# A change to a kernel

A Trainium2 kernel in raw Bass. Each change is traced through the code before it is run; then its result is given, and at the end why.

## The inputs

From the reference program:

~~~python
D_MODEL = 1024
BATCH = 1
SEQ = 256
DEPTH = 4
CTX_LEN = 256
GRID_W = 64
N_MIXERS = 4
QBLOCK = 128
ROPE_THETA = 10000.0
NORM_EPS = 1e-6
LN_EPS = 1e-5
N_MOD = 6
A_HEADS = 16
A_KV_HEADS = 4
A_HEAD_DIM = 64
B_HEADS = 8
B_HEAD_DIM = 64
C_HEADS = 4
C_KEY_DIM = D_MODEL // 2
C_VAL_DIM = D_MODEL
C_GATE_RANK = 16
C_GATE_NORMALIZER = 16.0
C_CHUNK = 64
D_HEADS = 16
D_HEAD_DIM = 64
WIN_R = 8
WIN_C = 16
FF_DIM = 2816
CONV_W = 3
DEEPNORM_ALPHA = (2 * DEPTH) ** 0.25
DEEPNORM_BETA = (8 * DEPTH) ** -0.25
kernel_name = "hybrid_diffusion_interleaved_block"
~~~

The reference program's inputs, by name, type and shape:

~~~text
x: float32 [1, 256, 1024]
c: float32 [1, 1024]
ctx: float32 [1, 256, 1024]
c_ctx: float32 [1024]
mod_w: float32 [4, 1024, 6144]
mod_b: float32 [4, 6144]
ln1_g: float32 [4, 1024]
ln1_b: float32 [4, 1024]
ffn_w_up: float32 [4, 1024, 5632]
ffn_conv_w: float32 [4, 3, 5632]
ffn_conv_b: float32 [4, 5632]
ffn_w_down: float32 [4, 2816, 1024]
ln2_g: float32 [4, 1024]
ln2_b: float32 [4, 1024]
a_w_qkv: float32 [1, 1024, 1536]
a_q_norm: float32 [1, 64]
a_k_norm: float32 [1, 64]
a_w_o: float32 [1, 1024, 1024]
b_w_qkv: float32 [1, 1024, 3072]
b_lambda_q1: float32 [1, 64]
b_lambda_k1: float32 [1, 64]
b_lambda_q2: float32 [1, 64]
b_lambda_k2: float32 [1, 64]
b_subln: float32 [1, 128]
b_w_o: float32 [1, 1024, 1024]
c_w_in: float32 [1, 1024, 3104]
c_w_gate_fwd: float32 [1, 16, 512]
c_b_gate_fwd: float32 [1, 512]
c_w_gate_bwd: float32 [1, 16, 512]
c_b_gate_bwd: float32 [1, 512]
c_norm: float32 [1, 256]
c_w_o: float32 [1, 1024, 1024]
d_w_qkv: float32 [1, 1024, 3072]
d_rpb: float32 [1, 16, 15, 31]
d_w_o: float32 [1, 1024, 1024]
~~~

## The kernel

This version passes the check below. Parts that the changes do not touch are left out, as marked.

~~~python
import math
from contextlib import ExitStack
import numpy as np
import concourse.bass as bass
import concourse.mybir as mybir
f32, f32r = mybir.dt.float32, mybir.dt.float32r
ACT, ALU = mybir.ActivationFunctionType, mybir.AluOpType
AX = mybir.AxisListType.X
P = 128
D, DEPTH = 1024, 4
CTX, LAT = 256, 256
T = CTX + LAT
DT = D // P
# ... lines 14 to 17 left out
A_HEADS, A_KV, B_HEADS, C_HEADS, D_HEADS, HD = 16, 4, 8, 4, 16, 64
# ... lines 19 to 22 left out
SCALE = HD ** -0.5
LAM_INIT = 0.8 - 0.6 * math.exp(-0.3 * 1)
R_MODB, R_LN1G, R_LN1B, R_LN2G, R_LN2B, R_CB, R_CW = 0, 48, 56, 64, 72, 80, 124
R_LAYER = 256
K_ID, K_SWAP, K_ONES, K_HEAD, K_COS, K_SIN, K_EPS = 0, 128, 256, 384, 512, 768, 1024
K_N = 1032
SLOTS = 4
AHEAD = SLOTS - 1
PREMOD = 2
SLAB = 1024
NB = 512
# ... lines 34 to 68 left out
    def up(self, ins, by=1):
# ... lines 70 to 135 left out
def build_program(nc, a, layers=DEPTH, probe=None):
    slabs, freed, start = make_plan(layers)
    n_slabs = len(slabs)
    ctx = ExitStack()
    with ctx:
# ... lines 141 to 146 left out
        xn = place("xn", [P, DT, T])
# ... lines 148 to 154 left out
        prm = place("prm", [P, DEPTH * R_LAYER])
# ... lines 156 to 163 left out
        cond = place("cond", [P, 2, DT])
        cond4 = place("cond4", [P, DT, 4], f32r)
        small = place("small", [P, 32])
# ... lines 167 to 181 left out
        tok = place("tok", [P, 4, D], at=at)
        rows = place("rows", [P, 8, P], at=at)
# ... lines 184 to 225 left out
        bank = [nc.alloc_psum_tensor(f"bank{b}", [P, NB], f32) for b in range(8)]
        LN_SUM, LN_SQ, MOD_ACC, MOD_T = bank[4], bank[5], bank[6], bank[7]
        def sem(name):
            return ctx.enter_context(nc.semaphore(name))
# ... lines 230 to 232 left out
        s_cst, s_cond, s_tok, s_rows, s_small, s_bias_in = (sem(n) for n in (
            "consts_in", "cond_in", "tokens_in", "rows_in", "small_in", "bias_in"))
        s_cond_t, s_cond_a, s_cond_v, s_rows_t, s_rows_v, s_tok_t = (sem(n) for n in (
# ... lines 236 to 238 left out
        s_y, s_sum, s_sqd, s_qsum, s_stats, s_mean, s_var, s_rstd, s_cen, s_xn = (sem(n) for n in (
# ... lines 240 to 246 left out
        s_lam_p, s_lam_d, s_lam_e, s_gains = (sem(n) for n in (
# ... lines 248 to 261 left out
        ident, swap, ones, heads = (cst[:, c:c + P] for c in (K_ID, K_SWAP, K_ONES, K_HEAD))
# ... lines 263 to 277 left out
        def src(s):
            kind = s[0]
            if kind == "mod":
                _, i, g, q = s
                return a["mod_w"][i, 2 * q * P:(2 * q + 2) * P, g * NB:(g + 1) * NB].rearrange("(k p) c -> p k c", p=P), 2
# ... lines 283 to 318 left out
        def _(sp):
            sp.dma_start(cst[:], a["k_const"]).then_inc(s_cst, 16)
            sp.dma_start(cond_row[0:DT, :], a["c_ctx"].rearrange("(k p) -> k p", p=P)).then_inc(s_cond, 16)
            sp.dma_start(cond_row[DT:2 * DT, :], a["c"][0].rearrange("(k p) -> k p", p=P)).then_inc(s_cond, 16)
            def load(n):
                source, nk = src(slabs[n])
                if n >= SLOTS:
                    sp.wait_ge(s_hi, n - SLOTS + 1)
                    sp.wait_ge(s_lo, n - SLOTS + 1)
                dst = raw[n % SLOTS][:, 0:width(slabs[n])].rearrange("p (k c) -> p k c", k=nk)
# ... lines 329 to 334 stand in the diff
                    n += 1
                    continue
                i = rolled[0]
                per = 8 if i + 1 < layers else 4
                with sp.Fori(0, FT // 2) as it:
                    for c in range(per):
                        s = slabs[n + c]
                        sp.wait_ge(s_hi, n + c - SLOTS + 1 + per * it)
                        sp.wait_ge(s_lo, n + c - SLOTS + 1 + per * it)
                        if s[0] == "up":
                            source = a["ffn_w_up"][i, :, bass.ds(s[2] + 2 * P * it, P)]
                        else:
                            source = a["mod_w"][i + 1, 2 * s[3] * P:(2 * s[3] + 2) * P, bass.ds(NB * s[2] + NB * it, NB)]
                        nk = 8 if s[0] == "up" else 2
                        sp.dma_start(raw[(n + c) % SLOTS][:].rearrange("p (k c) -> p k c", k=nk),
                                     source.rearrange("(k p) c -> p k c", p=P)).then_inc(loaded[(n + c) % SLOTS], 16)
                n += per * (FT // 2)
            sp.wait_ge(s_outv, 4)
            sp.dma_start(a["out"][0].rearrange("(t p) d -> p t d", p=P), out_tok[:]).then_inc(s_out, 16)
            sp.wait_ge(s_out, 16)
        @block.scalar
# ... lines 356 to 364 stand in the diff
                slot = n % SLOTS
                act.wait_ge(loaded[slot], 16 * (n // SLOTS + 1) + 16 * (per // SLOTS) * it)
                if n >= SLOTS:
                    act.wait_ge(s_used, n - SLOTS + 1 + per * it)
                w = SLAB if per else width(slabs[n])
                nc.scalar.activation(whi[slot][:, 0:w], raw[slot][:, 0:w], ACT.Copy).then_inc(s_hi, 1)
            def make_h(st, c):
                cf = coef[st % 2]
                for k in range(DT):
                    act.wait_ge(s_xn, DT * st + k + 1)
# ... lines 375 to 378 left out
                    for s, cc in segs(c):
                        ins = nc.scalar.activation(res_t[k % 2][:, cc], xn[:, k, cc], ACT.Identity,
# ... lines 381 to 384 left out
            def residual(st, n, fg, per, c):
                i = st // 2
                def square(dt):
# ... lines 388 to 390 left out
                    nc.scalar.activation((sq if dt else acc_q)[:, c], xn[:, dt, c], ACT.Square).then_inc(s_sqd, 1)
                if st % 2:
                    nc.scalar.preload_act_table_set("natural_log_exp_and_others")
                for dt in range(DT):
                    for q in range(per):
                        split(n + q + AHEAD)
# ... lines 397 to 408 left out
                    for m in mods_after("wo", dt) if st == 0 else ():
                        split(n + AHEAD)
                        n += 1
                square(DT - 1)
                if st % 2 == 0 and i + 1 < layers:
                    for q in range(PREMOD):
                        split(n + q + AHEAD)
# ... lines 416 to 418 left out
                nc.scalar.activation(rstd[:, c], rstd[:, c], ACT.Exp, scale=-0.5).then_inc(s_rstd, 1)
# ... lines 420 to 423 left out
            def qkv_norm_rope(n, fg):
                S = att[0]
                def roots(ft):
# ... lines 427 to 429 left out
                    root(rsa[ft % 2][:], bank[4][:], 1.0 / HD).then_inc(S["rs_ready"], 1)
# ... lines 431 to 453 left out
            def qkv_plain(i, n, fg):
                S = att[i]
                for ft in range(16):
# ... lines 457 to 463 left out
                    nc.scalar.activation(dst, source, ACT.Identity,
                                         scale=SCALE if ft < 8 else 1.0).then_inc(s_free["act"], 1)
                for q in range(8):
                    split(n + 16 + q + AHEAD)
            def attention(i):
# ... lines 469 to 478 left out
                for u in range(len(U) + 6):
# ... lines 480 to 506 left out
                    if w >= 0 and w % per_o == per_o - 1:
# ... lines 508 to 510 left out
                        if i == 1:
                            nc.scalar.activation(sqb[:], bank[6 + o % 2][:], ACT.Square).then_inc(S["squared_h"], 1)
                            act.wait_ge(S["ss_full"], o + 1)
                            root(rsb[:], bank[5][:], 1.0 / (2 * HD)).then_inc(S["rs_ready"], 1)
# ... lines 515 to 521 left out
            def gate(S, u):
                b = 16 + C_HEADS * (u % 2) + u // 2
                act.wait_ge(S["gate_full"], u + 1)
                if u:
                    act.wait_ge(S["cum"], u)
                step.up(nc.scalar.activation(soft[:], bank[7][:], ACT.Abs, bias=small[:, b:b + 1]))
                act.wait_ge(s_act, step.n)
                step.up(nc.scalar.activation(soft[:], soft[:], ACT.Exp, scale=-1.0))
                act.wait_ge(s_act, step.n)
                nc.scalar.activation(soft[:], soft[:], ACT.Ln, bias=one).then_inc(S["gate_soft"], 1)
# ... lines 532 to 558 left out
            def qkv_gla(n, fg):
# ... lines 560 to 574 left out
                for g in range(4):
                    split(n + 16 + 2 * g + AHEAD)
                    if g == 0:
                        gate(S, 0)
                        gate(S, 1)
                    elif g < 3:
                        decays(g - 1, 0, (8, 4)[g - 1])
                    split(n + 16 + 2 * g + 1 + AHEAD)
            def gla():
# ... lines 584 to 606 left out
                for w in range(C_ITEMS):
                    if gates_at(w):
                        gate(S, gates_at(w))
# ... lines 610 to 619 left out
                    if w % 4 == 3:
                        head_squares(w // 4)
                head_root(C_HEADS - 1)
                head_hi(C_HEADS - 1)
            for n in range(AHEAD):
                split(n)
            act.wait_ge(s_lam_d, 1)
            nc.scalar.activation(small[:, 11:13], bank[5][:, 0:2], ACT.Exp).then_inc(s_lam_e, 1)
            act.wait_ge(s_cond_t, 1)
            nc.scalar.activation(cond[:].rearrange("p s k -> p (s k)"), bank[4][:, 0:16], ACT.Silu).then_inc(s_cond_a, 1)
            act.wait_ge(s_cond_a, 1)
            for s in range(2):
                ins = nc.scalar.activation(cond4[:, :, 2 * s], cond[:, s, :], ACT.Copy)
            ins.then_inc(s_cond_a, 1)
            for n in range(16):
                split(n + AHEAD)
            for i in range(layers):
                st = 2 * i
                nc.scalar.preload_act_table_set("natural_log_exp_and_others")
                make_h(st, cols(i, "head"))
                n, fg = start["qkv", i]
                if i == 0:
# ... lines 642 to 665 left out
                def two_tiles(it, first=False):
                    for u in range(2):
                        for k in range(2):
                            at_slab = n + per // 2 * u + k
                            split(at_slab + AHEAD, it, per)
                            act.wait_ge(s_used, at_slab + 1 + per * it)
                            tile = FT * k + u + 2 * it
                            nc.scalar.activation(
                                conv[k][u][:, c], bank[2 * u + k][:, c], ACT.Identity,
                                bias=prm[:, bass.ds(R_LAYER * i + R_CB + tile, 1)],
                                scale=prm[:, bass.ds(R_LAYER * i + R_CW + 2 * FT + tile, 1)]).then_inc(s_tap1, 1)
# ... lines 677 to 681 left out
                        for q in range(2 if per == 8 else 0):
                            split(n + 4 * u + 2 + q + AHEAD, it, per)
# ... lines 684 to 687 left out
                for q in range(PREMOD if per == 8 else 0):
                    split(start["postmod", i][0] + q + AHEAD)
                n, fg = start["down", i]
                residual(st + 1, n, fg, 3, c)
            for k in range(DT):
                act.wait_ge(s_xn, DT * 2 * layers + k + 1)
# ... lines 694 to 697 left out
        def _(dve):
            step = Count(s_dve)
            def link(ins):
                step.up(ins)
                dve.wait_ge(s_dve, step.n)
            def split(n, it=0, per=0):
                if n >= n_slabs:
                    return
                slot = n % SLOTS
                dve.wait_ge(s_hi, n + 1 + per * it)
                w = SLAB if per else width(slabs[n])
                nc.vector.tensor_tensor(wlo[slot][:, 0:w], raw[slot][:, 0:w], whi[slot][:, 0:w].bitcast(f32),
                                        ALU.subtract).then_inc(s_lo, 1)
# ... lines 711 to 715 left out
            def mod_evacuate(i, c0, c1, turned):
                dve.wait_ge(s_mod_t, turned)
                v = MOD_T[:, 0:N_MOD * DT * 2].rearrange("p (c s) -> p c s", s=2)
                for s in range(2):
                    ins = nc.vector.tensor_tensor(modT[i % 2][:, c0:c1, s], v[:, c0:c1, s],
                                                  prm[:, R_LAYER * i + c0:R_LAYER * i + c1], ALU.add)
                ins.then_inc(s_mod_in, 1)
# ... lines 723 to 736 left out
            def scale_xn(st, k, c):
# ... lines 738 to 740 left out
                nc.vector.tensor_tensor(xn[:, k, c], xn[:, k, c], rstd[:, c], ALU.mult).then_inc(s_xn, 1)
            def make_h(st, c):
                if st:
                    scale_xn(st, 0, c)
                for k in range(DT):
# ... lines 746 to 748 left out
                    nc.vector.tensor_tensor(h_lo[:, k, c], res_t[k % 2][:, c], h_hi[:, k, c].bitcast(f32),
                                            ALU.subtract).then_inc(s_hlo, 1)
            def residual(st, n, fg, per, c):
# ... lines 752 to 756 left out
                for dt in range(DT):
# ... lines 758 to 761 left out
                    nc.vector.scalar_tensor_tensor(xn[:, dt, c], xn[:, dt, c], coef[st % 2][:, 4, dt:dt + 1],
                                                   res_t[dt % 2][:, c], ALU.mult, ALU.add).then_inc(s_y, 1)
                    if dt >= 2:
                        add_square(dt - 1)
                    for m in mods_after("wo", dt) if st == 0 else ():
                        split(n + AHEAD)
# ... lines 768 to 770 left out
                if st == 0:
                    mod_evacuate(0, 36, 48, 12)
                add_square(DT - 1)
                if st % 2 == 0 and st // 2 + 1 < layers:
                    for q in range(PREMOD):
                        split(n + q + AHEAD)
                dve.wait_ge(s_stats, st + 1)
                nc.vector.tensor_scalar(mean[:, c], LN_SUM[:, c], 1.0 / D, None, ALU.mult).then_inc(s_mean, 1)
                dve.wait_ge(s_mean, st + 1)
                link(nc.vector.scalar_tensor_tensor(acc_s[:, c], mean[:, c], -1.0, mean[:, c], ALU.mult, ALU.mult))
                link(nc.vector.scalar_tensor_tensor(acc_q[:, c], LN_SQ[:, c], 1.0 / D, acc_s[:, c], ALU.mult, ALU.add))
                nc.vector.tensor_scalar(acc_q[:, c], acc_q[:, c], 0.0, LN_EPS, ALU.max, ALU.add).then_inc(s_var, 1)
            def v_out(n, fg, groups):
                for g in range(groups):
                    for q in range(2):
                        split(n + 2 * g + q + AHEAD)
# ... lines 787 to 793 left out
            def rope(S, ft, ps, tmp):
# ... lines 795 to 797 left out
                nc.vector.tensor_tensor(tmp[:], ps, sin, ALU.mult)
                link(nc.vector.tensor_tensor(qk[:, ft, CTX:T], qk[:, ft, CTX:T], cos, ALU.mult))
                nc.vector.tensor_tensor(qk[:, ft, CTX:T], qk[:, ft, CTX:T], tmp[:], ALU.add).then_inc(S["qk_ready"], 1)
            def qkv_norm_rope(n, fg):
                S = att[0]
                def norm(ft):
                    dve.wait_ge(S["rs_ready"], ft + 1)
                    nc.vector.scalar_tensor_tensor(qk[:, ft, :], bank[(fg + ft) % 4][:],
                                                   small[:, 14:15] if ft < 8 else small[:, 1:2],
                                                   rsa[ft % 2][:], ALU.mult, ALU.mult).then_inc(s_free["dve"], 1)
                for ft in range(10):
                    split(n + AHEAD)
# ... lines 810 to 813 left out
                        rope(S, ft - 2, bank[5][:, 0:LAT], rope_t)
                    for m in mods_after("qkv", ft):
                        split(n + AHEAD)
                        n += 1
# ... lines 818 to 827 stand in the diff
                    split(n + ft + AHEAD)
                    if i == 1 and ft >= 1:
                        rope(S, ft - 1, bank[4 + (ft - 1) % 2][:, 0:LAT], rope_b)
                if i == 1:
                    rope(S, 15, bank[5][:, 0:LAT], rope_b)
                v_out(n + 16, fg + 16, 4)
            def attention(i):
# ... lines 835 to 848 left out
                for u in range(len(U) + 6):
# ... lines 850 to 865 left out
                    if 0 <= w < len(U):
# ... lines 867 to 870 left out
                        link(ins)
                        r1 = stat[:, 4, w:w + 1]
                        if maps == 1:
                            nc.vector.tensor_scalar(p1[w % 3][:, 0:nk], p1[w % 3][:, 0:nk], r1, None,
                                                    ALU.mult).then_inc(S["p_ready"], 1)
                        else:
                            nc.vector.tensor_scalar(p1[w % 3][:, 0:nk], p1[w % 3][:, 0:nk], r1, None, ALU.mult)
                            link(nc.vector.tensor_tensor(stat[:, 5, w:w + 1], stat[:, 5, w:w + 1], small[:, 13:14],
                                                         ALU.mult))
                            nc.vector.scalar_tensor_tensor(p1[w % 3][:, 0:nk], p2[w % 3][:, 0:nk],
                                                           stat[:, 5, w:w + 1], p1[w % 3][:, 0:nk],
                                                           ALU.mult, ALU.add).then_inc(S["p_ready"], 1)
                    w = u - 5
                    if w >= 0 and w % per_o == per_o - 1:
                        o = w // per_o
                        c = slice(CTX, T) if i == 3 else slice(0, T)
                        if i == 1:
# ... lines 888 to 890 left out
                            nc.vector.scalar_tensor_tensor(o32[:], bank[6 + o % 2][:], small[:, 15:16], rsb[:],
                                                           ALU.mult, ALU.mult).then_inc(S["o_normed"], 1)
# ... lines 893 to 897 left out
                        nc.vector.tensor_tensor(lo, source, hi, ALU.subtract).then_inc(S["o_lo"], 1)
            def gate(S, u):
                b = 16 + C_HEADS * (u % 2) + u // 2
                dve.wait_ge(S["gate_soft"], u + 1)
                if u:
                    dve.wait_ge(S["cum"], u)
                nc.vector.tensor_scalar(gate_min[:], bank[7][:], small[:, b:b + 1], 0.0, ALU.add,
                                        ALU.min).then_inc(S["gate_min"], 1)
# ... lines 906 to 918 left out
            def query(w, l):
# ... lines 920 to 923 left out
                if l < LEVELS:
# ... lines 925 to 927 left out
                    nc.vector.tensor_tensor(half(dst, l, not bwd), half(qk[:, hd, cw], l, not bwd),
                                            half(rel[j % REL][:], l, not bwd), ALU.mult).then_inc(S["q_dec"], 1)
                else:
                    if w >= 2:
                        dve.wait_ge(S["o_full"], 2 * w - 2)
                    nc.vector.tensor_tensor(q_dec[w % 2][:], qk[:, hd, cw], start_dec[w % 2][:],
                                            ALU.mult).then_inc(S["q_dec"], 1)
# ... lines 935 to 937 left out
            def qkv_gla(n, fg):
                S = att[2]
                for ft in range(16):
                    split(n + ft + AHEAD)
                    if ft == 5:
                        dve.wait_ge(S["z_hi"], 1)
                        nc.vector.tensor_tensor(z_lo[:], z_raw[:], z_hi[:].bitcast(f32), ALU.subtract).then_inc(S["z_lo"], 1)
# ... lines 945 to 958 left out
            def gla():
# ... lines 960 to 974 left out
                def next_state(c):
# ... lines 976 to 981 left out
                    else:
                        dve.wait_ge(S["state"], states(c) - 1)
                        end = ci.start if bwd else ci.stop - 1
                        nc.vector.scalar_tensor_tensor(state[c % 4 % 2][:], state[(c % 4 - 1) % 2][:],
                                                       start_dec[c // 2 % 2][:, end:end + 1], bank[7][:, 0:C_HV],
                                                       ALU.mult, ALU.add).then_inc(S["state"], 1)
# ... lines 988 to 992 left out
                def head_gated(hd):
                    dve.wait_ge(S["rs_ready"], hd + 1)
                    for v in range(2):
                        nc.vector.scalar_tensor_tensor(o_head[v][:], o_head[v][:], small[:, 3 + v:4 + v], rstd[:],
                                                       ALU.mult, ALU.mult).then_inc(S["o_normed"], 1)
                    for v in range(2):
                        dve.wait_ge(S["o_normed"], 2 * hd + v + 1)
                        nc.vector.tensor_tensor(o_head[v][:], o_head[v][:], qk[:, 8 + 2 * hd + v, :],
                                                ALU.mult).then_inc(S["o_gated"], 1)
                def head_lo(hd):
                    for v in range(2):
                        dve.wait_ge(S["o_hi"], 2 * hd + v + 1)
                        nc.vector.tensor_tensor(h_lo[:, 2 * hd + v, :], o_head[v][:],
                                                h_hi[:, 2 * hd + v, :].bitcast(f32), ALU.subtract).then_inc(S["o_lo"], 1)
                for w in range(C_ITEMS):
                    add_levels(2 * w)
                    if gates_at(w):
                        gate(S, gates_at(w))
# ... lines 1011 to 1022 left out
                        head_lo(w // 4 - 1)
                    if w % 4 == 3:
                        head_copy(w // 4)
                head_gated(C_HEADS - 1)
# ... lines 1027 to 1032 stand in the diff
            nc.vector.tensor_tensor(small[0:HD, 10:11], small[0:HD, 7:8], small[0:HD, 8:9], ALU.mult).then_inc(s_lam_p, 1)
            nc.vector.tensor_scalar(small[:, 14:15], small[:, 0:1], SCALE, None, ALU.mult)
            link(nc.vector.tensor_scalar(small[:, 15:16], small[:, 2:3], 1.0 - LAM_INIT, None, ALU.mult))
# ... lines 1036 to 1059 stand in the diff
                coefficients(st, mod_events(i, 0))
                make_h(st, cols(i, "head"))
                n, fg = start["qkv", i]
                if i == 0:
# ... lines 1064 to 1077 left out
                def round_rest(j, u):
                    dve.wait_ge(s_ghi, FT * i + 1 + j)
                    nc.vector.tensor_tensor(g_lo[:, bass.ds(j, 1), c], g32[u][:, c].unsqueeze(1),
                                            g_hi[:, bass.ds(j, 1), c].bitcast(f32), ALU.subtract).then_inc(s_glo, 1)
                def two_tiles(it, first=False):
                    for u in range(2):
                        for k in range(2):
                            at_slab = n + per // 2 * u + k
                            split(at_slab + AHEAD, it, per)
# ... lines 1087 to 1096 left out
                            nc.vector.scalar_tensor_tensor(dst[:, :, 1:LAT], ps[:, :, 0:LAT - 1], prm[:, bass.ds(w, 1)],
                                                           dst[:, :, 1:LAT], ALU.mult, ALU.add).then_inc(s_tap2, 1)
                            dve.wait_ge(s_tap2, 2 * FT * i + group + 1 + 4 * it)
                            nc.vector.scalar_tensor_tensor(dst[:, :, 0:LAT - 1], ps[:, :, 1:LAT],
                                                           prm[:, bass.ds(4 * FT + w, 1)],
                                                           dst[:, :, 0:LAT - 1], ALU.mult, ALU.add).then_inc(s_free["dve"], 1)
                            if k == 0 and not (first and u == 0):
                                round_rest(2 * it - 1 + u, 1 - u)
                        if per == 8:
                            for q in range(2):
                                split(n + 4 * u + 2 + q + AHEAD, it, per)
# ... lines 1108 to 1121 left out
            for q in range(4):
                dve.wait_ge(s_outt, q + 1)
                nc.vector.tensor_copy(out_tok[:, q // 2, NB * (q % 2):NB * (q % 2) + NB], bank[q][:]).then_inc(s_outv, 1)
        @block.gpsimd
        def _(pool):
            def residual(st, c):
                for dt in range(DT):
                    pool.wait_ge(s_y, DT * st + dt + 1)
                    if dt == 0:
                        nc.gpsimd.tensor_copy(acc_s[:, c], xn[:, 0, c]).then_inc(s_sum, 1)
                    else:
                        pool.wait_ge(s_sum, DT * st + dt)
                        nc.gpsimd.tensor_tensor(acc_s[:, c], acc_s[:, c], xn[:, dt, c], ALU.add).then_inc(s_sum, 1)
                pool.wait_ge(s_mean, st + 1)
                for k in range(DT):
                    nc.gpsimd.tensor_tensor(xn[:, k, c], xn[:, k, c], mean[:, c], ALU.subtract).then_inc(s_cen, 1)
            def gla():
# ... lines 1139 to 1146 left out
                def relative(w, l):
# ... lines 1148 to 1158 left out
                    nc.gpsimd.tensor_tensor(rel[j % REL][:].rearrange("p (n s) -> p n s", s=n2), v,
                                            v[:, :, ref:ref + 1].broadcast_to([P, 2 * CH // n2, n2]),
                                            ALU.subtract).then_inc(S["rel"], 1)
                for l in range(REL_AHEAD):
                    relative(0, l)
                for w in range(C_ITEMS):
                    hd, bwd, cw = item_of(w)
                    for l in range(8):
# ... lines 1167 to 1170 left out
                        if l < LEVELS:
# ... lines 1172 to 1174 left out
                            nc.gpsimd.tensor_tensor(half(dst, l, bwd), half(qk[:, 4 + hd, cw], l, bwd),
                                                    half(rel[j % REL][:], l, bwd), ALU.mult).then_inc(S["k_dec"], 1)
                        else:
                            if w >= 2:
                                pool.wait_ge(S["turned"], states(2 * w - 3))
                            nc.gpsimd.tensor_tensor(k_end[w % 2][:], qk[:, 4 + hd, cw], rel[j % REL][:],
                                                    ALU.mult).then_inc(S["k_dec"], 1)
            for i in range(layers):
# ... lines 1183 to 1192 left out
                with pool.Fori(0, FT // 2) as it:
                    for u in range(2):
                        pool.wait_ge(s_silu, FT * i + u + 1 + 2 * it)
                        pool.wait_ge(s_free["dve"], freed[fg][1] + 2 * u + 1 + 4 * it)
                        nc.gpsimd.tensor_tensor(g32[u][:, c], conv[0][u][:, c], conv[1][u][:, c],
                                                ALU.mult).then_inc(s_gmul, 1)
                residual(2 * i + 1, c)
        @block.tensor
        def _(pe):
            mm = nc.tensor.matmul
            def three(out, w_hi, w_lo, x_hi, x_lo, first, last, moving_w=False):
                for n, (w, x) in enumerate(((w_hi, x_hi), (w_hi, x_lo), (w_lo, x_hi))):
                    l, r = (x, w) if moving_w else (w, x)
                    ins = mm(out, l, r, start=first and n == 0, stop=last and n == 2)
# ... lines 1207 to 1234 left out
            def mod_slab(n, group, q, it=0, per=0):
# ... lines 1236 to 1239 left out
                for k in range(2):
                    for part, w in enumerate((whi, wlo)):
                        ins = mm(MOD_ACC[0:4, :], cond4[:, 2 * q + k, :], w[slot][:, NB * k:NB * k + NB],
                                 start=q == 0 and k == 0 and part == 0, stop=q == 3 and k == 1 and part == 1)
                ins.then_inc(s_used, 1)
            def mod_turn(group, it=0):
# ... lines 1246 to 1251 left out
                for b in range(4):
                    ins = mm(MOD_T[:, bass.ds(8 * g + 2 * b + 8 * it, 2)], mod_row[:, b * P:(b + 1) * P], sel,
                             start=True, stop=True)
                ins.then_inc(s_mod_t, 1)
            def stats(st, c):
                pe.wait_ge(s_sum, DT * (st + 1))
# ... lines 1258 to 1269 stand in the diff
                        for k in range(DT):
                            slot, wc = (n + k // 4) % SLOTS, slice(256 * (k % 4), 256 * (k % 4) + 256)
                            tc = slice(tt * P, tt * P + P)
                            ins = three(out, whi[slot][:, wc], wlo[slot][:, wc], h_hi[:, k, tc], h_lo[:, k, tc],
                                        k == 0, k == DT - 1, moving_w=True)
                            if tt == 3 and k % 4 == 3:
                                ins.then_inc(s_used, 1)
                    n, fg = n + 2, fg + 2
            def swapped(S, ft, ps):
                mm(ps, swap, qk[:, ft, CTX:T], start=True, stop=True).then_inc(S["swapped"], 1)
            def qkv_norm_rope(n, fg):
                S = att[0]
                def squares(ft):
# ... lines 1283 to 1285 left out
                    mm(bank[4][:], heads, sqa[ft % 2][:], start=True, stop=True).then_inc(S["ss_full"], 1)
                def turn(ft):
                    pe.wait_ge(s_free["dve"], freed[fg + ft][1])
                    if ft:
                        pe.wait_ge(S["qk_ready"], ft)
                    swapped(S, ft, bank[5][:, 0:LAT])
                for ft in range(10):
# ... lines 1293 to 1297 left out
                    if ft >= 2:
                        turn(ft - 2)
                    for m in mods_after("qkv", ft):
                        if m % 4 == 0 and m:
                            mod_turn(3 + m // 4)
# ... lines 1303 to 1311 stand in the diff
                    c = slice(CTX, T) if i == 3 and ft < 8 else slice(0, T)
                    group_free(fg + ft)
                    if ft == 1:
                        project_pair(n, (bank[fg % 4], bank[(fg + 1) % 4]), h_hi, h_lo, c, (s_hlo, 2 * i * DT))
                    elif ft:
                        project(n + ft, bank[(fg + ft) % 4], h_hi, h_lo, c)
                    if i == 1 and ft:
                        turn(S, ft - 1, fg)
                if i == 1:
                    turn(S, 15, fg)
                v_project(n + 16, fg + 16, 4)
            def turn(S, ft, fg):
                pe.wait_ge(s_free["act"], freed[fg + ft][1])
                if ft >= 2:
                    pe.wait_ge(S["qk_ready"], ft - 1)
                swapped(S, ft, bank[4 + ft % 2][:, 0:LAT])
            def attention(i):
# ... lines 1329 to 1341 left out
                def score(u):
# ... lines 1343 to 1350 left out
                    for m in range(maps):
                        if i == 1:
                            r, qt, b = slice(HD * m, HD * m + HD), hd, bank[(2 * u + m) % 4]
                            keys = qk[r, 8 + hd, 0:nk]
                        else:
                            r, qt, b = slice(HD * (hd % 2), HD * (hd % 2) + HD), hd // 2, bank[u % 4]
                            keys = kd[r, hd // (A_HEADS // A_KV), 0:nk] if i == 0 else qk[r, 8 + qt, 0:nk]
                        mm(b[:, 0:nk], qk[r, qt, q0:q0 + P], keys, start=True, stop=True).then_inc(S["score_full"], 1)
                for u in range(-1, len(U) + 6):
                    w = u - 6
                    if i == 1 and w >= 0 and w % per_o == per_o - 1:
                        o = w // per_o
                        pe.wait_ge(S["squared_h"], o + 1)
                        mm(bank[5][:], ones, sqb[:], start=True, stop=True).then_inc(S["ss_full"], 1)
# ... lines 1365 to 1367 left out
                    if 0 <= w < len(U):
# ... lines 1369 to 1373 left out
                        for kt in range(2 if U[w][1] == 0 else 4):
                            ins = nc.tensor.transpose(pb[:, kt * P:kt * P + P], p1[w % 3][:, kt * P:kt * P + P], ident)
# ... lines 1376 to 1378 left out
                    if u >= 4 and u % 2 == 0 and u - 4 < len(U):
# ... lines 1380 to 1385 left out
                        if i == 1:
                            out, vc = bank[6 + o % 2][:, CTX * s:CTX * s + 256], slice(2 * HD * hd, 2 * HD * hd + 2 * HD)
                        else:
                            r0 = HD * (hd % 2)
                            vh = hd // (A_HEADS // A_KV) if i == 0 else hd
                            out, vc = bank[6 + o % 2][r0:r0 + HD, CTX * s:CTX * s + 256], slice(HD * vh, HD * vh + HD)
                        kts = 2 if s == 0 else 4
                        for kt in range(kts):
                            ins = mm(out, v_tok[:, kt, vc], pt[p % 2][:, kt, :], start=kt == 0, stop=kt == kts - 1)
                        ins.then_inc(S["pv_full"], 1)
            def gate(S, u):
                if u:
                    pe.wait_ge(S["gate_soft"], u)
                    pe.wait_ge(S["gate_min"], u)
                if u >= 2:
                    pe.wait_ge(S["state"], states(4 * u - 7))
                rows_u = slice(32 * (u % 2), 32 * (u % 2) + C_RANK)
                mm(bank[7][:], w_gate[rows_u, CH * (u // 2):CH * (u // 2) + CH], zT[rows_u, :],
                   start=True, stop=True).then_inc(S["gate_full"], 1)
            def qkv_gla(n, fg):
                S = att[2]
                for ft in range(16):
# ... lines 1408 to 1412 left out
                    if ft == 11:
                        pe.wait_ge(S["z_lo"], 1)
                        for k in range(DT):
                            ins = three(bank[4][0:64, :], z_hi[:, k, :], z_lo[:, k, :], h_hi[:, k, :], h_lo[:, k, :],
                                        k == 0, k == DT - 1)
# ... lines 1418 to 1424 stand in the diff
                    hd, bwd, p, ci, cs = chunk_of(c)
                    w = c // 2
                    pe.wait_ge(S["q_dec"], 8 * w + LEVELS)
# ... lines 1428 to 1432 left out
                    for l in range(3):
                        n = CH >> l
                        for b in range(0, CH, n):
                            v = slice(ci.start + b, ci.start + b + n)
                            mm(out[b:b + n, b:b + n], ks[w % 2][:, l, v], qs[w % 2][:, l, v], start=l == 0, stop=l == 2,
                               skip_group_check=True)
                    for l in range(3, 8):
                        plane = l - 2
                        out = bank[2 * (c % 2) + plane // 4][:, CH * (plane % 4):CH * (plane % 4) + CH]
                        if l < LEVELS:
                            ins = mm(out, ks[w % 2][:, l, ci], qs[w % 2][:, l, ci], start=True, stop=True)
                        else:
                            ins = mm(out, qk[:, 4 + hd, cs], qk[:, hd, cs], start=True, stop=True)
                    ins.then_inc(S["score_full"], 1)
                def turn_keys(c):
                    hd, bwd, p, ci, cs = chunk_of(c)
                    w = c // 2
                    if c % 4 < 3:
# ... lines 1451 to 1455 left out
                        nc.tensor.transpose(bank[6][:, 0:CH], k_end[w % 2][:, ci], ident).then_inc(S["turned"], 1)
                def chunk(c):
# ... lines 1458 to 1467 left out
                    for v in range(2):
                        vc = slice(CH * v, CH * v + CH)
                        ins = mm(bank[4 + v][:, cs], vals[:, vc], scores[:], start=c % 8 == 0,
                                 stop=c % 8 == 7 and c % 4 == 0, skip_group_check=True)
                        if c % 4:
                            ins = mm(bank[4 + v][:, cs], state[(c % 4 - 1) % 2][:, vc], q_dec[w % 2][:, ci], start=False,
                                     stop=c % 8 == 7, skip_group_check=True)
                    ins.then_inc(S["o_full"], 1)
                    if c % 4 < 3:
# ... lines 1477 to 1482 left out
                        mm(bank[7][:, 0:C_HV], k_endT[:], vals, start=True, stop=True).then_inc(S["update_full"], 1)
                def squares_sum(hd, c):
                    pe.wait_ge(S["squared"], hd + 1)
                    pe.wait_ge(S["k_endT"], states(c))
                    for v in range(2):
                        ins = mm(bank[6][:], ones, sq_head[v][:], start=v == 0, stop=v == 1)
# ... lines 1489 to 1493 left out
                for c in range(n_chunks):
                    if c % 2 == 0 and gates_at(c // 2):
                        gate(S, gates_at(c // 2))
# ... lines 1497 to 1502 left out
                squares_sum(C_HEADS - 1, n_chunks - 1)
            pe.wait_ge(s_cst, 16)
            pe.wait_ge(s_cond, 32)
            nc.tensor.transpose(bank[4][:, 0:16], cond_row[:], ident[0:16, 0:16]).then_inc(s_cond_t, 1)
            pe.wait_ge(s_small, 16)
# ... lines 1508 to 1529 stand in the diff
                n, fg = start["qkv", i]
                if i == 0:
                    qkv_norm_rope(n, fg)
                elif i == 2:
# ... lines 1534 to 1594 left out
def kernel(**inputs):
# ... lines 1596 to 1611 left out
    small = zeros((32, P), _np.float32)
    small[0], small[1] = _np.tile(data.pop("a_q_norm")[0], 2), _np.tile(data.pop("a_k_norm")[0], 2)
# ... lines 1614 to 1628 left out
~~~

## The check

Each version is built for the chip and then run in the instruction-level simulator with its race detector on. The run must end, and the outputs must be finite and agree with the reference within bounds. A version can fail by a data race, a semaphore race, a deadlock, NaN or inf, wrong values, a read of memory that it has not written, or a refusal by the build. The simulator fills memory that was never written with NaN and refuses most reads of bytes that still belong to an earlier tile. The race detector takes semaphore waits and drains, with what follows from them, as order. Queue order serves between TensorE's matmuls and transposes, except in the row-tile case below; on another engine it does not order a compute instruction's write after an earlier compute instruction's read, whatever the distance. It also counts as data races, when nothing orders them, two engines on one PSUM bank and 32-partition quadrant, reads included; two matmuls from different row tiles of one tiling mode into one bank and quadrant; and two Pool instructions in which different Q7 cores both read or both write the same 16 partitions, the cores being counted from each operand's start partition. A wait on an engine's compute instruction covers its earlier compute instructions. Most reads of SBUF or PSUM bytes last written under another tensor's name are refused, padding included.

## Change 1, to the kernel above

~~~diff
--- before.py
+++ after.py
@@ -329,6 +329,12 @@
                 sp.dma_start(dst, source).then_inc(loaded[n % SLOTS], 16)
             n = 0
             while n < n_slabs:
+                if n == 4:
+                    sp.dma_start(rows[:], a["rows"].rearrange("(r p) d -> p r d", p=P)).then_inc(s_rows, 16)
+                if n == 6:
+                    sp.dma_start(tok[:, 0:2, :], a["ctx"][0].rearrange("(t p) d -> p t d", p=P)).then_inc(s_tok, 16)
+                if n == 8:
+                    sp.dma_start(tok[:, 2:4, :], a["x"][0].rearrange("(t p) d -> p t d", p=P)).then_inc(s_tok, 16)
                 rolled = [i for i in range(layers) if start["up", i][0] == n]
                 if not rolled:
                     load(n)
@@ -356,9 +362,6 @@
         def _(act):
             step = Count(s_act)
             act.dma_start(small_row[:], a["small"]).then_inc(s_small, 16)
-            act.dma_start(rows[:], a["rows"].rearrange("(r p) d -> p r d", p=P)).then_inc(s_rows, 16)
-            act.dma_start(tok[:, 0:2, :], a["ctx"][0].rearrange("(t p) d -> p t d", p=P)).then_inc(s_tok, 16)
-            act.dma_start(tok[:, 2:4, :], a["x"][0].rearrange("(t p) d -> p t d", p=P)).then_inc(s_tok, 16)
             def split(n, it=0, per=0):
                 if n >= n_slabs:
                     return
@@ -818,10 +821,10 @@
                         if m % 4 == 3:
                             mod_row_copy(4 + m // 4, n - 1)
                 norm(9)
-                mod_evacuate(0, 16, 36, 9)
                 rope(S, 8, bank[5][:, 0:LAT], rope_t)
                 rope(S, 9, bank[5][:, 0:LAT], rope_t)
                 v_out(n, fg + 10, 1)
+                mod_evacuate(0, 16, 36, 9)
             def qkv_plain(i, n, fg):
                 S = att[i]
                 for ft in range(16):
@@ -1027,6 +1030,13 @@
                 head_lo(C_HEADS - 1)
             nc.vector.memset(unit_gb[:, 0, :], 1.0)
             link(nc.vector.memset(unit_gb[:, 1, :], 0.0))
+            for n in range(AHEAD):
+                split(n)
+            dve.wait_ge(s_cond_a, 2)
+            for s in range(2):
+                ins = nc.vector.tensor_tensor(cond4[:, :, 2 * s + 1], cond[:, s, :],
+                                              cond4[:, :, 2 * s].bitcast(f32), ALU.subtract)
+            ins.then_inc(s_cond_v, 1)
             dve.wait_ge(s_cond_t, 2)
             link(nc.vector.tensor_copy(small[:], bank[5][:, 0:32]))
             nc.vector.tensor_tensor(small[0:HD, 9:10], small[0:HD, 5:6], small[0:HD, 6:7], ALU.mult)
@@ -1036,24 +1046,19 @@
             dve.wait_ge(s_lam_e, 1)
             link(nc.vector.tensor_tensor(small[:, 13:14], small[:, 12:13], small[:, 11:12], ALU.subtract))
             link(nc.vector.tensor_scalar(small[:, 13:14], small[:, 13:14], LAM_INIT, None, ALU.subtract))
-            for n in range(AHEAD):
-                split(n)
-            dve.wait_ge(s_cond_a, 2)
-            for s in range(2):
-                ins = nc.vector.tensor_tensor(cond4[:, :, 2 * s + 1], cond[:, s, :],
-                                              cond4[:, :, 2 * s].bitcast(f32), ALU.subtract)
-            ins.then_inc(s_cond_v, 1)
-            for b in range(2):
-                dve.wait_ge(s_rows_t, b + 1)
-                nc.vector.tensor_copy(prm[:, NB * b:NB * b + NB], bank[2 + b][:]).then_inc(s_rows_v, 1)
-            dve.wait_ge(s_rows_v, 2)
-            for k in range(DT):
-                dve.wait_ge(s_tok_t, k + 1)
-                nc.vector.tensor_copy(xn[:, k, :], bank[k % 2][:]).then_inc(s_xn, 1)
             for g in range(4):
                 for q in range(4):
                     split(4 * g + q + AHEAD)
                 mod_row_copy(g, 4 * g + 3)
+                if g == 0:
+                    for b in range(2):
+                        dve.wait_ge(s_rows_t, b + 1)
+                        nc.vector.tensor_copy(prm[:, NB * b:NB * b + NB], bank[2 + b][:]).then_inc(s_rows_v, 1)
+                if g in (1, 2):
+                    for k in range(4 * g - 4, 4 * g):
+                        dve.wait_ge(s_tok_t, k + 1)
+                        nc.vector.tensor_copy(xn[:, k, :], bank[k % 2][:]).then_inc(s_xn, 1)
+            dve.wait_ge(s_rows_v, 2)
             mod_evacuate(0, 0, 16, 4)
             for i in range(layers):
                 st = 2 * i
@@ -1258,12 +1263,12 @@
                 mm(LN_SUM[:, c], ones, acc_s[:, c], start=True, stop=True)
                 pe.wait_ge(s_qsum, 7 * (st + 1))
                 mm(LN_SQ[:, c], ones, acc_q[:, c], start=True, stop=True).then_inc(s_stats, 1)
-            def v_project(n, fg, groups, between=None):
+            def v_project(n, fg, groups, between={}):
                 for g in range(groups):
                     split_ready(n + 1)
                     for tt in range(4):
-                        if between and g == 0 and tt == 2:
-                            between()
+                        if g == 0 and tt in between:
+                            between[tt]()
                         if tt % 2 == 0:
                             group_free(fg + tt // 2)
                         out = bank[(fg + tt // 2) % 4][:, 256 * (tt % 2):256 * (tt % 2) + 256]
@@ -1303,9 +1308,8 @@
                         mod_slab(n, 4 + m // 4, m % 4)
                         n += 1
                 squares(9)
+                v_project(n, fg + 10, 1, between={1: lambda: turn(8), 3: lambda: turn(9)})
                 mod_turn(8)
-                turn(8)
-                v_project(n, fg + 10, 1, between=lambda: turn(9))
             def qkv_plain(i, n, fg):
                 S = att[i]
                 for ft in range(16):
@@ -1418,7 +1422,7 @@
                         ins.then_inc(S["z_full"], 1)
                 pe.wait_ge(S["z_copied"], 1)
                 gate(S, 0)
-                v_project(n + 16, fg + 16, 4, between=lambda: gate(S, 1))
+                v_project(n + 16, fg + 16, 4, between={2: lambda: gate(S, 1)})
             def gla():
                 S = att[2]
                 def levels(c):
@@ -1508,22 +1512,24 @@
             nc.tensor.transpose(bank[5][:, 0:32], small_row[:], ident[0:32, 0:32]).then_inc(s_cond_t, 1)
             pe.wait_ge(s_lam_p, 1)
             mm(bank[5][:, 0:2], ones[0:HD, :], small[0:HD, 9:11], start=True, stop=True).then_inc(s_lam_d, 1)
-            pe.wait_ge(s_rows, 16)
-            for b in range(2):
-                for r in range(4):
-                    ins = nc.tensor.transpose(bank[2 + b][:, r * P:r * P + P], rows[:, 4 * b + r, :], ident)
-                ins.then_inc(s_rows_t, 1)
-            pe.wait_ge(s_tok, 32)
-            for k in range(DT):
-                if k >= 2:
-                    pe.wait_ge(s_xn, k - 1)
-                for tt in range(4):
-                    ins = nc.tensor.transpose(bank[k % 2][:, tt * P:tt * P + P], tok[:, tt, k * P:k * P + P], ident)
-                ins.then_inc(s_tok_t, 1)
             pe.wait_ge(s_cond_v, 1)
             for g in range(4):
                 for q in range(4):
                     mod_slab(4 * g + q, g, q)
+                if g == 0:
+                    pe.wait_ge(s_rows, 16)
+                    for b in range(2):
+                        for r in range(4):
+                            ins = nc.tensor.transpose(bank[2 + b][:, r * P:r * P + P], rows[:, 4 * b + r, :], ident)
+                        ins.then_inc(s_rows_t, 1)
+                if g in (1, 2):
+                    pe.wait_ge(s_tok, 32)
+                    for k in range(4 * g - 4, 4 * g):
+                        if k >= 2:
+                            pe.wait_ge(s_xn, k - 1)
+                        for tt in range(4):
+                            ins = nc.tensor.transpose(bank[k % 2][:, tt * P:tt * P + P], tok[:, tt, k * P:k * P + P], ident)
+                        ins.then_inc(s_tok_t, 1)
                 mod_turn(g)
             for i in range(layers):
                 st = 2 * i
~~~

### Trace

1. The hunks, in the diff's order:
- SP loop: the `rows` load (s_rows) goes before load(4), and the `tok` halves (s_tok) before load(6) and load(8).
- ACT: the same three DMAs leave its queue.
- DVE `qkv_norm_rope`: `mod_evacuate(0, 16, 36, 9)` moves behind `v_out`.
- DVE start: splits 0..2, the wait `s_cond_a` 2, the `cond4` low parts and `s_cond_v` move ahead of the lambda arithmetic on `small`.
- DVE start: the `prm` copies (banks 2, 3) and `xn` copies (banks 0, 1) move into the g loop. The wait `s_rows_v` 2 stays, behind that loop.
- PE `v_project`: `between` becomes a dict of callbacks keyed by tt.
- PE `qkv_norm_rope`: turn(8) and turn(9) run inside `v_project`, and mod_turn(8) follows it.
- PE `qkv_gla`: the call takes the new form with key 2.
- PE start: the row and token transposes move into the g loop.

2. SP loop, by hand. `n` rises by one per trip until a rolled region, and the first slabs are the 16 mod slabs of the start, so n = 4, 6 and 8 are each met once. load(4) waits s_hi and s_lo ≥ 1, load(5) ≥ 2, load(6) ≥ 3, load(7) ≥ 4. `rows` therefore goes out after loads 0..3 with no wait, the first `tok` half after s_lo ≥ 2, and the second after s_lo ≥ 4. The totals stay 16 on s_rows and 32 on s_tok, which are the values PE waits for. Each DMA writes a buffer whose readers wait for the full count; the Trainium skill's DMA page states that only the full 16 means that all data landed. The two halves share s_tok, but the wait is for the sum of both, 32. The placement addresses behind `at=at` are left out.

3. ACT hunk. Only DMA issues leave. No ACT wait goes with them, so the rest of the ACT stream keeps its order.

4. DVE start, new order. After the memsets it runs splits 0, 1, 2, each with `dve.wait_ge(s_hi, n + 1 + per * it)`. ACT makes s_hi 1..3 through its own `for n in range(AHEAD): split(n)`, because loads 0..2 need nothing. s_lo reaches 3.

5. The next DVE line is `dve.wait_ge(s_cond_a, 2)`. Question: can s_cond_a reach 2 at this point? Its printed increments are on ACT: the Silu gives 1 and the second Copy into `cond4` gives 2. The ACT lines before them, which the diff leaves alone, are:
 - `act.wait_ge(s_lam_d, 1)`
 - `nc.scalar.activation(small[:, 11:13], bank[5][:, 0:2], ACT.Exp).then_inc(s_lam_e, 1)`
 - `act.wait_ge(s_cond_t, 1)`
 
 So ACT stops after split(2) until s_lam_d ≥ 1.

6. Who gives s_lam_d? PE does: `mm(bank[5][:, 0:2], ones[0:HD, :], small[0:HD, 9:11], ...).then_inc(s_lam_d, 1)`, directly behind `pe.wait_ge(s_lam_p, 1)`. PE gets that far: s_cst 16, s_cond 32 and s_small 16 come from DMAs issued without waits, and its two transposes raise s_cond_t to 2.

7. Who gives s_lam_p? DVE does, in `nc.vector.tensor_tensor(small[0:HD, 10:11], ...).then_inc(s_lam_p, 1)`. In the old order it came after `dve.wait_ge(s_cond_t, 2)` and the copy of `small`, and before the wait for s_cond_a. In the new order it comes after `dve.wait_ge(s_cond_a, 2)` on the same in-order stream. The cycle is:
 - DVE waits for s_cond_a = 2, which ACT makes after s_lam_d;
 - ACT waits for s_lam_d = 1, which PE makes after s_lam_p;
 - PE waits for s_lam_p = 1, which DVE makes after s_cond_a.
 
 Every value in it is still 0.

8. Could another increment break the cycle? The s_lam_p line is the only printed one that raises it, and it names one product of two head vectors. No hunk adds an increment to s_lam_p, s_lam_d or s_cond_a, and none moves the ACT wait. The waits are whole program steps with constants 1, 1 and 2, so no timing choice avoids them. SP stops too: load(6) passes with s_lo = 3, and load(7) wants 4.

9. Does anything fail before that point? Up to the stop, DVE writes `unit_gb` and wlo slots 0..2, ACT writes whi slots 0..2, and PE transposes into banks 4 and 5. Nobody reads those banks yet, because ACT's Silu and DVE's `small` copy lie behind the blocked waits. The `rows` and first `tok` loads land with no reader started. Loads 4, 5 and 6 reuse raw slots 0, 1 and 2 after s_hi and s_lo cover the splits that read them. No race shows here.

10. The g loops, taken as if they were reached. PE runs slabs 0..3, then the row transposes into banks 2 and 3, then mod_turn(0). DVE runs splits 3..6, the row copy and the two `prm` copies. For g = 1, k = 0..3, PE waits s_xn ≥ 1 at k = 2 and ≥ 2 at k = 3; g = 2 continues with k = 4..7 and ends at s_xn ≥ 6. DVE's copies for k = 0..3 and 4..7 match. The second `tok` half needs s_lo ≥ 4, and split(3) comes before PE's token wait. `prm` is read by `mod_evacuate` behind `dve.wait_ge(s_rows_v, 2)`. This part closes by its own counts.

11. `qkv_norm_rope`: turn(8) at tt = 1 needs qk_ready 8, and turn(9) at tt = 3 needs 9, made by DVE's rope 8. DVE runs rope 8 and rope 9 before `v_out`, and neither waits on the v groups in a printed line. `mod_evacuate` waits for nine turns, and mod_turn(8) follows `v_project` on PE, whose group waits are left out. The dict form with key 2 keeps the old place of gate(S, 1), and the `{}` default is never written to.

12. Weighing. Steps 5 to 7 form a three-engine wait cycle at the very start, certain on every schedule and ahead of every other changed part. Nothing earlier reads unwritten bytes or collides. The forecast is that the run stops in a deadlock with DVE on s_cond_a, ACT on s_lam_d and PE on s_lam_p.

Verdict before the run: it deadlocks (chance of passing: 2 in 100).

### Result

The version deadlocked.

~~~text
DeadlockException: Deadlock detected!
simulate(): machine quiescent with 25 timeline(s) still parked — deadlock:
  core 0 I-10550: parked on SemWait { wait: SyncWait { sync_type: semaphore, id: 148, ant_name: Some("lambda_products"), wait_mode: sem_ge_imm, wait_value: Some(1), wait_reg: None }, receive_overhead_ns: 29 }
  core 0 I-1281: parked on SemWait { wait: SyncWait { sync_type: semaphore, id: 149, ant_name: Some("lambda_dots"), wait_mode: sem_ge_imm, wait_value: Some(1), wait_reg: None }, receive_overhead_ns: 8 }
  core 0 I-173: parked on SemWait { wait: SyncWait { sync_type: semaphore, id: 104, ant_name: Some("slab_hi_ready"), wait_mode: sem_ge_imm, wait_value: Some(4), wait_reg: None }, receive_overhead_ns: 0 }
[cut]
~~~

## Trying a fix

Steps 5 to 7 found this. PE is parked on `lambda_products` >= 1 and ACT on `lambda_dots` >= 1; `slab_hi_ready` >= 4 is SP at load(7), as step 8 says. DVE's park on `s_cond_a` must lie in the cut part. DVE has to raise `s_lam_p` before it waits there.

~~~diff
--- before.py
+++ after.py
@@ -1033,9 +1033,4 @@
             for n in range(AHEAD):
                 split(n)
-            dve.wait_ge(s_cond_a, 2)
-            for s in range(2):
-                ins = nc.vector.tensor_tensor(cond4[:, :, 2 * s + 1], cond[:, s, :],
-                                              cond4[:, :, 2 * s].bitcast(f32), ALU.subtract)
-            ins.then_inc(s_cond_v, 1)
             dve.wait_ge(s_cond_t, 2)
             link(nc.vector.tensor_copy(small[:], bank[5][:, 0:32]))
@@ -1044,4 +1039,9 @@
             nc.vector.tensor_scalar(small[:, 14:15], small[:, 0:1], SCALE, None, ALU.mult)
             link(nc.vector.tensor_scalar(small[:, 15:16], small[:, 2:3], 1.0 - LAM_INIT, None, ALU.mult))
+            dve.wait_ge(s_cond_a, 2)
+            for s in range(2):
+                ins = nc.vector.tensor_tensor(cond4[:, :, 2 * s + 1], cond[:, s, :],
+                                              cond4[:, :, 2 * s].bitcast(f32), ALU.subtract)
+            ins.then_inc(s_cond_v, 1)
             dve.wait_ge(s_lam_e, 1)
             link(nc.vector.tensor_tensor(small[:, 13:14], small[:, 12:13], small[:, 11:12], ALU.subtract))
~~~

DVE now raises `s_lam_p` after waiting only for `s_cond_t` 2, so PE, ACT and then `s_cond_a` 2 follow. The splits stay early and `s_cond_v` still precedes the last lambda steps. No count changes. The remaining risk is a fault hidden behind the stop: the moved `mod_evacuate`, which reads bank 7 after `v_out`, or buffers sharing the space of `tok` and `rows`. By the printed counts both moved loops close, which outweighs that. Chance of passing: 85 in 100.

The patched version passed the check.

The run confirms that the patch cures the fault; it was not run on a chip. The `cond4` low parts no longer precede the `small` copy and products. "waiting only for `s_cond_t` 2" is false: splits 0 to 2 first wait for s_hi 1 to 3. "DVE has to raise" goes too far: ACT's s_lam_d wait and the Exp that follows it could move behind the Copies. "By the printed counts" leans on left-out waits of `mod_row_copy` and `mod_turn`.

## Why change 1 failed

Each engine stops at an unmet wait in its own stream, as the code's in-order streams have it. In the first kernel, DVE's s_lam_p increment stood before its s_cond_a wait, and that place let the unchanged ACT and PE lines go on. The s_lam_e wait stood there too, but the patched version has it behind the s_cond_a wait and passes. A chip would hang too; the Trainium skill's page on debugging hangs names unsatisfiable semaphore waits as a cause.

The trace in hindsight. The forecast of a deadlock was right; steps 5 to 7 decided it. Step 12's "ahead of every other changed part" goes too far: SP had by then issued the moved `rows` and first `tok` loads, as step 9 says.

Step 10's s_xn values recount as k - 1: 1 and 2 at k = 2 and 3, and 6 at k = 7. Its "closes by its own counts" leaned on the left-out waits of `mod_row_copy` and `mod_turn`. Step 11 leaned on left-out lines for the group waits and part of `rope`; step 2 left the `at=at` placement open. The patched version keeps the SP, g-loop, `v_project` and `mod_evacuate` changes, so the check raised nothing against them there. The failing run itself never reached steps 10 and 11.

To carry over. When a change moves a wait ahead of an increment on the same engine, follow that increment through the other engines' in-order waits and see whether it feeds the very wait now placed before it.
